# A change to a kernel

A Trainium2 kernel in raw Bass. Each change is traced through the code before it is run; then its result is given, and at the end why.

## The inputs

From the reference program:

~~~python
D_MODEL = 1024
BATCH = 1
SEQ = 512
DEPTH = 2
GRID_W = 64
CTX_LEN = 256
N_MOD = 9
D_FF = 2816
MACARON = 0.5
A_HEADS = 8
QK_NOPE = 64
QK_ROPE = 32
V_DIM = 64
Q_RANK = 384
KV_RANK = 256
A_WIDTH = A_HEADS * V_DIM
ATTN_SCALE = 1.0 / math.sqrt(QK_NOPE + QK_ROPE)
ROPE_BASE = 10000.0
Q_BLOCK = 128
CHUNK = 128
B_GROUPS = 4
B_GROUP_CH = 128
B_WIDTH = B_GROUPS * B_GROUP_CH
OFF_KV = Q_RANK
OFF_KR = Q_RANK + KV_RANK
OFF_B = OFF_KR + QK_ROPE
IN_E = OFF_B + 2 * B_WIDTH
CONV_W = 31
LN_EPS = 1e-5
RMS_EPS = 1e-6
ALPHA = (2 * DEPTH) ** 0.25
BETA = (8 * DEPTH) ** -0.25
N_EVEN = (DEPTH + 1) // 2
N_ODD = DEPTH // 2
_first_inputs = first_inputs
_narrow_inputs = first_inputs
DEPTH_2 = 1
GLA_HEADS = 4
GLA_DK = 128
GLA_DV = 128
GLA_RANK = 16
GLA_TAU = 16.0
GLA_CHUNK = 16
DIL_PATTERNS = ((128, 1), (512, 4), (2048, 16))
DIL_GROUPS = 3
DIL_HEADS = 4
DIL_DH = 128
DIL_BLOCK = 128
N_GROUPS = 4
EXPERTS_PER_GROUP = 8
N_EXPERTS = N_GROUPS * EXPERTS_PER_GROUP
TOP_K = 2
def setup_inputs(seed=0):
    out = dict(first_inputs(seed))
    for name, value in second_inputs(seed + 1).items():
        if name != "x":
            out[name + "_2"] = value
    return out
def setup_inputs(seed=0):
    import zlib
    import numpy as np
    out = dict(_drawn_inputs(seed))
    spreads = {}
    factors = {'gla_out_norm_g_2': 3.579,
     'dil_q_norm_g_2': 8.0,
     'dil_k_norm_g_2': 8.0,
     'b_branch_gate_2': 8.0,
     'b_router_group_2': 6.793,
     'b_router_expert_2': 6.36,
     'norm2_g_2': 2.827}
    for name, (base, spread) in spreads.items():
        noise = np.random.default_rng([zlib.crc32(name.encode()), seed]).standard_normal(out[name].shape)
        drawn = base * np.exp(spread * noise) if base else spread * noise
        out[name] = jnp.asarray(drawn.astype(out[name].dtype))
    for name, factor in factors.items():
        out[name] = (out[name] * factor).astype(out[name].dtype)
    return out
~~~

## The kernel

This version passes the check below. Parts that the changes do not touch are left out, as marked.

~~~python
import math
from contextlib import ExitStack
import concourse.bass as bass
from concourse import mybir
P = 128
ACT = mybir.ActivationFunctionType
ALU = mybir.AluOpType
AXX = mybir.AxisListType.X
F32 = mybir.dt.float32
F32R = mybir.dt.float32r
U32 = mybir.dt.uint32
I32 = mybir.dt.int32
D = 1024
KD = D // P
S = 512
C = 256
T0 = S + C
ST = S // P
# ... lines 19 to 33 left out
GH = 4
# ... lines 35 to 37 left out
GROUPS = 3
# ... lines 39 to 44 left out
BLOCK = 32
# ... lines 46 to 49 left out
COLUMN = {}
# ... lines 51 to 66 left out
    def __init__(self, layer, first, count, conds, early=False):
        self.layer, self.first, self.count, self.conds, self.early = layer, first, count, conds, early
# ... lines 69 to 215 left out
        at = (1 - r % 2) * D + (r // 2) * 256 + i * 512
# ... lines 217 to 248 left out
def load_and_modulate(k, chosen, gate_rows):
    nc, a, W = k.nc, k.a, k.weights
    NT = T0 // P
    with ExitStack() as st:
        sb = lambda n, shape, dt=F32: st.enter_context(nc.sbuf_tensor(n, shape, dt))
# ... lines 254 to 269 left out
        turned = lambda j: half((4, 5, 7)[j % 3])
# ... lines 271 to 305 left out
        def _(pe):
# ... lines 307 to 317 left out
            def product(n):
                for piece in range(2):
                    pe.wait_ge(s_lo, 2 * n + piece + 1)
                    for part, w in enumerate((w_hi, w_lo)):
                        for q in range(2 * piece, 2 * piece + 2):
                            kk, r = (n, q) if n < KD else (2 * (n - KD) + q // 2, 4 + q % 2)
                            ins = pe.matmul(half(r), cond4[:, kk, :], w[:, n % 2, 512 * q:512 * q + 512],
                                            start=kk == 0 and part == 0, stop=kk == KD - 1 and part == 1)
                    ins.then_inc(s_done, 1)
# ... lines 327 to 427 left out
        for at, width in halves:
# ... lines 429 to 433 left out
        self.k, self.partial, self.conds, self.spare = k, partial, conds, spare
# ... lines 435 to 449 left out
def ffn_stage(k, name, l, s, idx, segments, extra=None, norm=None, gate=None):
# ... lines 451 to 456 left out
    with ExitStack() as st:
        sb = lambda n, shape, dt: st.enter_context(nc.sbuf_tensor(f"{name}_{n}", shape, dt))
# ... lines 459 to 470 left out
        if extra:
            acc, turned = sb("modulation_acc", [P, conds, 256], F32), sb("modulation_turned", [P, conds, 256], F32)
# ... lines 473 to 586 left out
        def _(dve):
# ... lines 588 to 632 left out
            def scaled(kk):
# ... lines 634 to 678 left out
class Boundary:
    def __init__(self, k, st, name, ledger, columns, bufs, operand, keeps=True, **changed):
        sb = lambda n: st.enter_context(k.nc.sbuf_tensor(f"{name}_{n}", [P, KD], F32))
        self.k, self.ledger, self.gain, self.shift, self.source = k, ledger, *columns, k.X
        self.h_hi, self.h_lo = operand
        self.R, self.ssq, self.sq, self.z = bufs
        self.A, self.B, self.AG, self.AB = (sb(n) for n in ("scale", "shift", "alpha_gain", "alpha_shift"))
# ... lines 686 to 690 left out
        self.nth = ledger.norms
# ... lines 692 to 727 left out
    def act_root(self, act, u, nth=0):
        R = self.R[:, self.half(u)]
# ... lines 730 to 732 left out
        self.inc(act.activation(R, R, ACT.Exp, scale=-0.5), "root", u)
# ... lines 734 to 742 left out
        self.inc(dve.tensor_tensor(total, total, self.x(u, order[KD - 1]), ALU.add), "summed", u)
# ... lines 744 to 770 left out
        at = self.half(u)
# ... lines 772 to 778 left out
        self.inc(pool.tensor_tensor(total, self.x(u, order[0]) if j == 1 else total, self.x(u, order[j]), ALU.add), "summed", u)
# ... lines 780 to 791 left out
    def act_keep(self, act, kk):
        act.wait_ge(self.ledger.rescaled, self.kept_before + kk + 1)
        act.activation(self.k.X[:, kk, 0:S], self.k.X[:, kk, 0:S], ACT.Identity, scale=self.AG[:, kk:kk + 1],
                       bias=self.AB[:, kk:kk + 1]).then_inc(self.ledger.kept, 1)
    def wait_kept(self, eng):
        eng.wait_ge(self.ledger.kept, self.kept_before + KD)
class Modulated(Boundary):
    def __init__(self, k, st, name, ledger, l, idx, ln, bufs, operand, bias=None):
        super().__init__(k, st, name, ledger, [k.col[:, COLUMN[n] + ln:COLUMN[n] + ln + KD] for n in ("ln_g", "ln_b")], bufs, operand)
        self.mod, self.idx, self.bias = k.mod[l], idx, bias
    def columns(self, dve):
        link = lambda ins: chained(dve, self.ledger.chain, self.ledger.n, ins)
        j = 24 * self.idx
        shift, scale = self.mod[:, 0, j:j + 8], self.mod[:, 0, j + 8:j + 16]
# ... lines 806 to 843 left out
        self.inc(dve.tensor_tensor(self.z[:, kk % 4, :], self.x(u, kk), self.R[:, self.half(u)], ALU.mult), "scaled", u)
# ... lines 845 to 851 left out
        at = self.half(u)
# ... lines 853 to 893 left out
        at = self.half(u)
# ... lines 895 to 901 left out
HALF = S // 2
# ... lines 903 to 927 left out
    def __init__(self, k, st, name, l, s, idx, extra, bufs, base, partial=None):
# ... lines 929 to 936 left out
                        sem("product"), sem("hidden_hi"), sem("hidden_lo"), sem("scaled"), sem("added"))
# ... lines 938 to 966 left out
        first, chunks = 2 * self.extra.first, (FGS + 1) * self.A
# ... lines 968 to 975 left out
        bank = (Y if c >= n else U if c % 2 else G)
# ... lines 977 to 1091 left out
    def dve_add(self, dve, i, n, c, summed=False):
# ... lines 1093 to 1101 left out
        before = sum(extras_of(n, self.extra)[:c])
# ... lines 1103 to 1138 left out
        first = self.extra.first
# ... lines 1140 to 1223 left out
        self.bias, self.wdw, self.bdw = (norm_columns(k, n) for n in ("o_b_pw1", "o_w_dw", "o_b_dw"))
# ... lines 1225 to 1369 left out
        at = SLOT * (2, 0, 1)[c]
# ... lines 1371 to 1440 left out
    def __init__(self, nb, gate, order, bank, following, first=0, done=None, free=(4, 6), sums=(3, 4, 1), adds=None):
        self.nb, self.gate, self.order, self.bank, self.following, self.first = nb, gate, order, bank, following, first
# ... lines 1443 to 1576 left out
        self.nb, self.following, self.after, self.order = nb, following, after, [list(range(KD))] * 2
# ... lines 1578 to 1607 left out
        nb, after = self.nb, self.after
# ... lines 1609 to 1627 left out
        sb = lambda n, shape, dt=F32: st.enter_context(nc.sbuf_tensor(f"trunk_{n}", shape, dt))
# ... lines 1629 to 1636 left out
        at = [W.taken]
# ... lines 1638 to 1798 left out
    before = k.X[:, 0, 0:T] if m == 1 else k.x_sum[:, 0:T]
    dve.tensor_tensor(k.x_sum[:, 0:T], before, k.X[:, m, 0:T], ALU.add).then_inc(done, 1)
class Job:
    def __init__(self, pe, act=None, dve=None, chunk=None):
        self.pe, self.act, self.dve, self.chunk = pe, act, dve, chunk
class InputNorm:
    def __init__(self, k, st, segments, z, squares, idx):
        sb = lambda n, shape: st.enter_context(k.nc.sbuf_tensor(f"n00_{n}", shape, F32))
        self.k, self.segments, self.z, self.idx = k, segments, z, idx
        self.sq, self.ssq, self.R = *squares, sb("rstd", [P, T0])
        self.A, self.B = sb("scale", [P, 2, KD]), sb("shift", [P, 2, KD])
# ... lines 1810 to 1822 left out
        for at, n in halves:
# ... lines 1824 to 1835 left out
    def act(self, act):
# ... lines 1837 to 1843 left out
        act.activation(self.R[:], self.R[:], ACT.Ln).then_inc(self.s_root, 1)
        act.wait_ge(self.s_root, 1)
        act.activation(self.R[:], self.R[:], ACT.Exp, scale=-0.5).then_inc(self.s_root, 1)
    def act_hi(self, act, x_hi, done):
        act.wait_ge(self.s_cols, 1)
        for i, (which, at, n, kk) in enumerate(self.steps()):
            act.wait_ge(self.s_z, i + 1)
            act.activation(x_hi[:, kk, at:at + n], self.z[:, kk % 2, at:at + n], ACT.Identity, bias=self.B[:, which, kk:kk + 1]).then_inc(done, 1)
    def dve_columns(self, dve):
        n = [0]
        link = lambda ins: chained(dve, self.s_chain, n, ins)
        gain, shift = (self.k.col[:, COLUMN[x]:COLUMN[x] + KD] for x in ("ln_g", "ln_b"))
# ... lines 1856 to 1879 left out
        which, at, n, kk = self.steps()[i]
# ... lines 1881 to 1885 left out
        for i, (which, at, n, kk) in enumerate(self.steps()):
# ... lines 1887 to 1901 left out
class Parts:
    def __init__(self, k, st, name, *sources, width=S, norm=None, ready=None, loaded=None):
        sb = lambda n, shape: st.enter_context(k.nc.sbuf_tensor(f"{name}_{n}", shape, F32R))
# ... lines 1905 to 1924 left out
    def chunk(self, kt=KD, cols=256):
# ... lines 1926 to 1950 left out
    def narrow_product(self, chunk, col=0, width=S):
        x_hi, x_lo, _ = self.rhs[0]
        n = self.cols[chunk]
        def pe_part(pe, bank, s):
            for kk in range(self.rows[chunk]):
                self.wait_chunk(pe, s, chunk, kk)
                at = slice(kk * n + col, kk * n + col + P)
                ins = split_product(pe, bank, self.w_hi[:, chunk % 2, at], self.w_lo[:, chunk % 2, at],
                                    x_hi[:, kk, :], x_lo[:, kk, :], self.halves(width), kk == 0, kk == self.rows[chunk] - 1)
            return ins
        return pe_part
    def token_jobs(self, dve, act=lambda t: None):
# ... lines 1963 to 1971 left out
        def part(t):
            def pe_part(pe, bank, s):
                if t == 0:
                    self.wait_chunk(pe, s, chunks[0], 0)
                    j = s.now
                    for u in range(ST):
                        if u:
                            s.bank_free(pe, j + u)
                        rows(pe, s.bank(j + u), u, 0)
                    self.wait_chunk(pe, s, chunks[1], 0)
                return rows(pe, bank, t, 1)
# ... lines 1983 to 1995 left out
    def product(self, chunk, m, source=0, first=False, width=S):
        x_hi, x_lo, at = self.rhs[source]
        kt = self.rows[chunk]
        hi, lo = (wide(w[:, chunk % 2, :], 256, kt) for w in (self.w_hi, self.w_lo))
        def pe_part(pe, bank, s):
            for kk in range(kt):
                self.wait_chunk(pe, s, chunk, kk)
                if first and source == 0 and self.loads:
                    pe.wait_ge(s.x_loads[kk // 2], 32)
                elif first and self.norm:
                    pe.wait_ge(s.x_lo, kt + kk + 1)
                elif first and (source or not self.ready):
                    pe.wait_ge(s.x_lo, at + kk + 1)
                ins = split_product(pe, bank, hi[:, kk, m * P:(m + 1) * P], lo[:, kk, m * P:(m + 1) * P],
                                    x_hi[:, kk, :], x_lo[:, kk, :], self.halves(width), kk == 0, kk == kt - 1)
            return ins
        return pe_part
def product_stage(k, name, jobs, used=(), pool=None, dve_first=None, dve_last=None, loads=(), pe_needs_loads=True, parts=None, later_loads=(), tail=None, ahead=0, behind=0):
# ... lines 2014 to 2020 left out
    with ExitStack() as st:
# ... lines 2022 to 2031 left out
        s.link = lambda eng, ins: chained(eng, s.chain, s.n_chain, ins)
        s.act_chain, n_act_chain = sem("act_chain"), [0]
        s.link_act = lambda act, ins: chained(act, s.act_chain, n_act_chain, ins)
        s.acts_before = lambda j: count(by_act, j)
        s.dves_before = lambda j: count(by_dve, j)
# ... lines 2037 to 2066 left out
        def _(sp):
            for dst, src in loads:
                sp.dma_start(dst, src).then_inc(s.load, 16)
            for dst, src, landed in later_loads:
                sp.dma_start(dst, src).then_inc(landed, 16)
# ... lines 2072 to 2123 left out
        def _(dve):
# ... lines 2125 to 2141 left out
            for j, job in enumerate(jobs):
                if job.dve:
                    nth = count(by_dve, j) - 1
                    if nth >= 2:
                        dve.wait_ge(s.dve, nth - 1)
# ... lines 2147 to 2155 left out
        if pool or norm or (parts and parts.loads):
            @block.gpsimd
            def _(gp):
                for n, dst, src in parts.loads if parts else ():
                    gp.dma_start(dst, src).then_inc(s.x_loads[n], 16)
# ... lines 2161 to 2164 left out
def feature_product(k, rhs, segments, weights, rows=P, cols=0, kt=KD, at_row=0):
    def pe_part(pe, bank, s):
        w = weights(pe)
        for kk in range(kt):
            for at, n in segments:
                ins = pe.matmul(bank[at_row:at_row + rows, at:at + n], w[:, kk, cols:cols + rows], rhs[:, kk, at:at + n],
                                start=kk == 0, stop=kk == kt - 1)
        return ins
# ... lines 2173 to 2180 left out
def token_product(k, lhs, t, halves, n=512):
    def pe_part(pe, bank, s):
        ws = [h(pe) for h in halves]
        for kk in range(KD):
            ins = pe.matmul(bank[:, 0:n], lhs[:, kk, t * P:(t + 1) * P], ws[kk // 4][:, kk % 4, 0:n],
                            start=kk == 0, stop=kk == KD - 1)
        return ins
    return pe_part
def even_mixer(k, room):
    nc, a = k.nc, k.a
    BOTH = [(0, 0, S), (1, S, C)]
    with ExitStack() as st:
        sb = lambda n, shape: st.enter_context(nc.sbuf_tensor(n, shape, F32))
# ... lines 2194 to 2207 left out
        with ExitStack() as inner:
# ... lines 2209 to 2220 left out
            def norm_job(x, squares, rstd, kt, n, width, gain, after):
                def pe_part(pe, bank, s):
                    pe.wait_ge(s.act, s.acts_before(after))
                    for kk in range(kt):
                        for at, w in parts.halves(n):
                            ins = pe.matmul(bank[:, at:at + w], k.ones[:], squares[:, kk, at:at + w], start=kk == 0, stop=kk == kt - 1)
                    return ins
# ... lines 2228 to 2230 left out
                def scale(dve, bank, s):
# ... lines 2232 to 2260 left out
            def gained(dve, bank, s):
                dve.wait_ge(s_sgu, 32)
                dve.wait_ge(s.dve, s.dves_before(gate_at + 1))
# ... lines 2264 to 2266 left out
            def shifted(dve, bank, s):
                dve.wait_ge(s.dve, s.dves_before(gate_at + 2))
# ... lines 2269 to 2271 left out
            def gelu(m):
                def act_part(act, bank, s):
                    if m == 0:
                        act.wait_ge(s.out, 5)
                    if m == 1:
                        act.wait_ge(s.dve, s.dves_before(gate_at))
# ... lines 2278 to 2286 left out
        sb = lambda n, shape: outer.enter_context(nc.sbuf_tensor(n, shape, F32))
        AB = room[:, 0:KD * S].rearrange("p (k t) -> p k t", k=KD)
# ... lines 2289 to 2294 left out
def even_heads(k, QT, KT, V, AB, CQ, CKV, KR, UT, VT, WS, BS, rope, swap, loaded):
    nc, a = k.nc, k.a
    QUAD = HEADS // 2
    with ExitStack() as st:
        sb = lambda n, shape: st.enter_context(nc.sbuf_tensor(n, shape, F32))
        WST, t1, QR = sb("WST", [P, 4, P]), sb("rot", [P, 2, S]), sb("q_rope", [P, 2, S])
        jobs = []
        def rotate(x, lo, hi, slot):
            def dve_part(dve, bank, s):
                s.link(dve, dve.tensor_tensor(t1[lo:hi, slot, :], bank[lo:hi, 0:S], rope[lo:hi, 1, :], ALU.mult))
                s.link(dve, dve.tensor_tensor(x, x, rope[lo:hi, 0, :], ALU.mult))
                return dve.tensor_tensor(x, x, t1[lo:hi, slot, :], ALU.add)
# ... lines 2307 to 2310 left out
        jobs.append(Job(swap_key, dve=rotate(KR[NOPE:QK, 0, 0:S], NOPE, QK, 0)))
        def columns(weights, x, segments, kt, at):
            def pe_part(pe, bank, s):
                w = weights(pe)
                for kk in range(kt):
                    for lo, n in segments:
                        ins = pe.matmul(bank[:, lo:lo + n], w[:, kk, at:at + P], x[:, kk, lo:lo + n], start=kk == 0, stop=kk == kt - 1)
                return ins
            return pe_part
        def turn_query(r, after):
            def pe_part(pe, bank, s):
                pe.wait_ge(s.act, s.acts_before(after))
                return pe.matmul(bank[:, 0:S], swap[:], QR[:, r, :], start=True, stop=True)
# ... lines 2324 to 2344 left out
        for h in range(0, HEADS, 2):
            def keys_out(act, bank, s, h=h):
                pair_out(KT, h, T0)(act, bank, s)
                r = h // QUAD
                act.wait_ge(s.dve, s.dves_before(rotated[r]))
# ... lines 2350 to 2369 left out
        jobs.append(Job(turn, act=lambda act, bank, s: act.activation(WST[:].rearrange("p g i -> p (g i)"), bank[:, 0:512], ACT.Copy)))
        turned = len(jobs)
        for c in range(ST):
            def mix(pe, bank, s, c=c):
                if c == 0:
                    pe.wait_ge(s.act, s.acts_before(turned))
# ... lines 2376 to 2389 left out
def latent_attention(k, QT, KT, V, AB, P_hi, P_lo):
# ... lines 2391 to 2393 left out
    with ExitStack() as st:
        sb = lambda n, shape: st.enter_context(nc.sbuf_tensor(n, shape, F32))
# ... lines 2396 to 2398 left out
        s_sc, s_mx, s_nm, s_exp, s_ri, s_pa, s_pd, s_t, s_hi, s_lo, s_pv, s_low, s_o = (
            sem("scores"), sem("max"), sem("negmax"), sem("exp"), sem("rinv"), sem("probs_act"), sem("probs_dve"), sem("turned"),
# ... lines 2401 to 2456 left out
        def _(dve):
            def top(n):
                dve.wait_ge(s_sc, n + 1)
                dve.reduce_max(mx[:, n % 8:n % 8 + 1], k.PS[n % 2][:, 0:T0], AXX).then_inc(s_mx, 1)
# ... lines 2461 to 2496 left out
        def _(act):
# ... lines 2498 to 2504 left out
            def norm(n):
                act.wait_ge(s_ri, n + 1)
                act.activation(Pr(n), Pr(n), ACT.Copy, scale=ri[:, n % 8:n % 8 + 1]).then_inc(s_pa, 1)
# ... lines 2508 to 2532 left out
def second_block(k, room, out, stop):
    nc = k.nc
    k.h_dram = [nc.dram_tensor(f"normed_input{i}", (P, KD, S), F32R).ap() for i in range(2)]
    with ExitStack() as st:
        R, OG = (room[:, at:at + GH * S].rearrange("p (h t) -> p h t", h=GH) for at in (0, GH * S))
        with ExitStack() as early:
            alibi_room = early.enter_context(nc.sbuf_tensor("alibi_room", [P, 2 * KD * S], F32))
        with ExitStack() as inner:
# ... lines 2541 to 2551 left out
            more_q = inner.enter_context(nc.sbuf_tensor("dil_q", [P, GROUPS * GH - 5, S], F32))
            key = sb("dil_k")
            by_head = lambda x, n: [x[:, i, :] for i in range(n)]
            dil = dict(q=by_head(R, GH) + [k.x_sum[:, 0:S]] + by_head(more_q, GROUPS * GH - 5),
                       k=by_head(key[:].rearrange("p g h t -> p (g h) t"), GROUPS * GH), v=sb("dil_v"))
            dilated_projection(k, operand, dil, tail)
            dilated_scores(k, dil, alibi_room, OA)
# ... lines 2559 to 2571 left out
        self.before = {g: sb(f"decay_before_in_{g}", [P, N]) for g in self.LEVELS}
# ... lines 2573 to 2599 left out
def linear_attention(k, operand, R, OG, tail):
    nc, a = k.nc, k.a
    with ExitStack() as st:
        sb = lambda n, shape: st.enter_context(nc.sbuf_tensor(n, shape, F32))
        Q, K, V = sb("gq", [P, GH, S]), sb("gk", [P, GH, S]), sb("gv", [P, ST, S])
        Z, KE = sb("gz", [P, GH, S]), sb("gk_to_end", [P, GH, S])
        q_quad, k_quad = sb("gq_quads", [P, GH, HALF]), sb("gk_quads", [P, GH, HALF])
# ... lines 2607 to 2612 left out
        with ExitStack() as inner:
# ... lines 2614 to 2616 left out
            jobs.append(Job(parts.narrow_product(w), chunk=w,
# ... lines 2618 to 2620 left out
            for h in range(GH):
                def decay(pe, bank, s, h=h):
                    if h == 0:
                        pe.wait_ge(s.load, 16 * s.n_loads)
                        pe.wait_ge(s.act, s.acts_before(lowrank - 1))
                    return pe.matmul(bank[:, 0:S], WA[0:GC, h * P:(h + 1) * P], LR[0:GC, :], start=True, stop=True)
                jobs.append(Job(decay, act=lambda act, bank, s, h=h: act.activation(E[:, h, :], bank[:, 0:S], ACT.Abs, bias=b(h)),
                                dve=lambda dve, bank, s, h=h: dve.tensor_scalar(Z[:, h, :], bank[:, 0:S], b(h), None, ALU.add)))
            query_job = len(jobs)
            def summed(h):
                def dve_part(dve, bank, s):
                    if h == 0:
                        dve.wait_ge(s.dve, s.dves_before(query_job - 1))
                    s.link(dve, dve.scalar_tensor_tensor(E[:, h, :], Z[:, h, :], 0.0, E[:, h, :], ALU.min, ALU.subtract))
                    s.link(dve, dve.tensor_tensor_scan(Z[:, h, :], reset[:], E[:, h, :], 0.0, ALU.mult, ALU.add))
                    z = by_chunk(Z[:, h, :])
                    return dve.tensor_tensor(by_chunk(KE[:, h, :]), z[:, :, GC - 1:GC].broadcast_to([P, NCH, GC]), z, ALU.subtract)
                return dve_part
            def exponentials(act, s, h):
                act.wait_ge(s.dve, s.dves_before(query_job + h))
                act.activation(KE[:, h, :], KE[:, h, :], ACT.Exp, scale=1.0 / GLA_TAU)
                s.link_act(act, act.activation(E[:, h, :], Z[:, h, :], ACT.Exp, scale=-1.0 / GLA_TAU))
                act.activation(Z[:, h, :], Z[:, h, :], ACT.Exp, scale=1.0 / GLA_TAU)
            def query(h):
                def act_part(act, bank, s):
                    if h == 0:
                        act.wait_ge(s.act, s.acts_before(query_job - 1))
                        s.link_act(act, act.activation(to_rows(E), to_rows(E), ACT.Exp, scale=-1.0))
                        act.activation(to_rows(E), to_rows(E), ACT.Ln, bias=1.0)
                    else:
                        exponentials(act, s, h - 1)
                    return act.activation(Q[:, h, :], bank[:, 0:S], ACT.Copy, scale=P ** -0.5)
# ... lines 2653 to 2659 left out
            def levels(h):
                def dve_part(dve, bank, s):
                    link = lambda ins: s.link(dve, ins)
                    if h == 0:
                        decays.dve_products(dve, link, Z)
                    dve.tensor_tensor(Q[:, h, :], Z[:, h, :], Q[:, h, :], ALU.mult)
                    link(dve.tensor_tensor(KE[:, h, :], KE[:, h, :], K[:, h, :], ALU.mult))
                    link(dve.tensor_tensor(K[:, h, :], E[:, h, :], K[:, h, :], ALU.mult))
                    dve.tensor_tensor(by_chunk(E[:, h, :]), by_chunk(KE[:, h, :]), decays.every(decays.behind[8], h), ALU.mult)
                    dve.tensor_tensor(by_chunk(Z[:, h, :]), by_chunk(Q[:, h, :]), decays.every(decays.before[8], h), ALU.mult)
                    for g, q, kk in ((2, q_pair, k_pair), (4, q_quad, k_quad)):
                        tokens = lambda x: x.rearrange("p (n c i) -> p n c i", c=g, i=GC)
                        among = lambda x, u: x.rearrange("p (n u c i) -> p n u c i", u=2, c=g, i=GC)[:, :, u, :, :]
                        dve.tensor_tensor(tokens(q[:, h, :]), among(Q[:, h, :], 1), decays.of(decays.before[g], h, g, 1), ALU.mult)
                        ins = dve.tensor_tensor(tokens(kk[:, h, :]), among(KE[:, h, :], 0), decays.of(decays.behind[g], h, g, 0), ALU.mult)
                    return ins
                return dve_part
            for of_act, of_dve in ((query, summed), (key, levels)):
                for h in range(GH):
                    if h % 2 == 0:
                        w = parts.chunk()
                    jobs.append(Job(parts.product(w, h % 2), chunk=w, act=of_act(h), dve=of_dve(h)))
# ... lines 2682 to 2689 left out
class ScanTail:
    def __init__(self, k, OG):
        self.k, self.first, self.OG = k, None, OG
        self.s_sum, self.s_ln, self.s_exp, self.s_gated, self.s_done = (k.sem(f"gs_{n}") for n in ("sums", "logs", "roots", "gated", "scaled"))
# ... lines 2694 to 2697 left out
    def act_log(self, act, t):
        act.wait_ge(self.s_sum, ST if t >= 2 else t + 1)
        act.activation(self.rs(t), self.sums(t).rearrange("p (h t) -> p h t", t=P), ACT.Ln, scale=1.0 / P, bias=self.k.rms_eps[:]).then_inc(self.s_ln, 1)
    def act_root(self, act, t):
        act.wait_ge(self.s_ln, t + 1)
        act.activation(self.rs(t), self.rs(t), ACT.Exp, scale=-0.5).then_inc(self.s_exp, 1)
# ... lines 2704 to 2720 left out
def gla_scan(k, parts, V, of_tile, masks, R, OG, tail):
    nc = k.nc
    N = ST * GH
    gain = norm_columns(k, "gla_out_norm_g_2")(0)
    with ExitStack() as st:
        sb = lambda n, shape: st.enter_context(nc.sbuf_tensor(f"gs_{n}", shape, F32))
        KET, AT, SS = sb("k_to_end_turned", [P, ST - 1, S]), sb("att", [P, 3, 2, P]), sb("states", [P, GH, 2, P])
        sq = sb("squares", [P, 2, GH, P])
        tail.first = sb("first_roots", [P, 2, GH, P])
        sem = lambda n: k.sem(f"gs_{n}")
        s_turn, s_ket, s_att, s_mask, s_kv, s_st, s_o, s_oc = (
            sem("turned"), sem("turned_copied"), sem("att"), sem("masked"), sem("kv"), sem("states"), sem("out"), sem("copied"))
# ... lines 2733 to 2743 left out
        def _(pe):
# ... lines 2745 to 2779 left out
            def sums(t):
# ... lines 2781 to 2783 left out
                pe.matmul(tail.sums(t), k.ones[:], sq[:, t % 2, :, :].rearrange("p h t -> p (h t)"), start=True, stop=True).then_inc(s_sum, 1)
# ... lines 2785 to 2798 left out
        def _(act):
            def turned(t):
                act.wait_ge(s_turn, t + 1)
                act.activation(KET[:, t, :], TURN, ACT.Copy).then_inc(s_ket, 1)
            def square(t):
# ... lines 2804 to 2806 left out
                act.activation(sq[:, t % 2, :, :], heads(OG, t), ACT.Square).then_inc(s_sq, 1)
            turned(0)
            for n in range(N):
                t, h = divmod(n, GH)
                if h == 1 and t + 1 < ST - 1:
                    turned(t + 1)
# ... lines 2813 to 2822 left out
        def _(dve):
            def gated(t):
                dve.wait_ge(s_sq, t + 1)
                dve.scalar_tensor_tensor(heads(OG, t), heads(OG, t), gain, heads(R, t), ALU.mult, ALU.mult).then_inc(s_gated, 1)
# ... lines 2827 to 2830 left out
                    dve.wait_ge(s_o, n - 2)
                dve.tensor_tensor(AT[:, n % 3, :, :], A(n).rearrange("p (w q) -> p w q", w=2), masks[:], ALU.mult).then_inc(s_mask, 1)
                if t < ST - 1:
                    dve.wait_ge(s_kv, n + 1)
                    if t:
                        dve.wait_ge(s_st, n - GH + 1)
                        dve.wait_ge(s_o, n - GH + 1)
                        ins = dve.scalar_tensor_tensor(SS[:, h, (t + 1) % 2, :], SS[:, h, t % 2, :], of_tile[:, h * ST + t:h * ST + t + 1], KV(n),
                                                       ALU.mult, ALU.add)
                    else:
                        ins = dve.tensor_copy(SS[:, h, 1, :], KV(n))
                    ins.then_inc(s_st, 1)
                if h == 2 and t:
                    gated(t - 1)
            tail.dve_scaled(dve, 0)
            tail.dve_scaled(dve, 1)
            gated(ST - 1)
            dve.wait_ge(s_gated, ST)
def dilated_projection(k, operand, dil, tail):
    nc, a = k.nc, k.a
    w = a["w_in_2"][0]
    with ExitStack() as st:
        sb = lambda n, shape: st.enter_context(nc.sbuf_tensor(n, shape, F32))
        parts = Parts(k, st, "d_in", ready=operand)
        spare = k.X[:, :, S:].rearrange("p (n u) t -> p n u t", u=2)
# ... lines 2856 to 2883 stand in the diff
                pe.wait_ge(s.act, s.acts_before(projected - 1))
                return pe.matmul(by_halves(bank[:, 0:S]), k.ones[:], sq(i), start=True, stop=True)
            def root(act, bank, s):
                if nth >= 2:
                    act.wait_ge(s.dve, s.dves_before(scaled[nth - 2]))
                s.link(act, act.activation(rms(nth), by_halves(bank[:, 0:S]), ACT.Ln, scale=1.0 / P, bias=k.rms_eps[:]))
                return act.activation(rms(nth), rms(nth), ACT.Exp, scale=-0.5)
            def scale(dve, bank, s):
                x = by_halves(dst[g * GH + m])
                return dve.scalar_tensor_tensor(x, x, gain, rms(nth), ALU.mult, ALU.mult)
            jobs.append(Job(pe_part, act=root, dve=scale))
        i, pending = 0, None
        for g in range(GROUPS):
            for dst, name in ((dil["q"], "dil_q_norm_g_2"), (dil["k"], "dil_k_norm_g_2")):
                for m in range(4):
# ... lines 2899 to 2910 stand in the diff
def dilated_scores(k, dil, shared, OA):
    nc = k.nc
    N = GH * ST
    keys = [[list(range(max(0, t - 1), t + 1)), list(range(t + 1)), list(range(t + 1))] for t in range(ST)]
    tiles = [[(g, kt) for g in range(GROUPS) for kt in keys[t][g]] for t in range(ST)]
    lumps = [-(-len(x) // 4) for x in tiles]
    first_lump = [sum(lumps[m % ST] for m in range(n)) for n in range(N + 1)]
    with ExitStack() as st:
        sb = lambda n, shape: st.enter_context(nc.sbuf_tensor(n, shape, F32))
        bias = shared[:, 0:ALIBI].rearrange("p (g h t) -> p g h t", g=GROUPS, h=GH)
        SC, PT = sb("dil_scores", [P, 3, 10 * P]), sb("dil_turned", [P, 2, 10 * P])
        mx, neg, rs, ri, rqs = sb("dmx", [P, 3]), sb("dneg", [P, 3]), sb("drs", [P, 3]), sb("dri", [P, 3]), sb("drq", [P, GROUPS * GH * ST])
        sem = lambda n: k.sem(f"ds_{n}")
        s_root, s_rq, s_sc, s_bias, s_mx, s_nm, s_exp, s_ri, s_p, s_t, s_c, s_o, s_oc = (
            sem("root"), sem("rq"), sem("scores"), sem("biased"), sem("max"), sem("negmax"), sem("exp"), sem("rinv"), sem("probs"),
            sem("turned"), sem("copied"), sem("out"), sem("out_copied"))
        s_alibi = [sem(f"alibi{h}") for h in range(GH)]
        block = st.enter_context(nc.Block())
        @block.sync
        def _(sp):
            for h in range(GH):
                sp.dma_start(bias[:, :, h, :], k.a["k_alibi"].rearrange("g h p c -> h p g c")[h]).then_inc(s_alibi[h], 16)
        B = lambda j: k.PS[j % 4 // 2][:, 512 * (j % 2):512 * (j % 2) + 512]
        T = lambda j: k.PS[2][:, 512 * (j % 2):512 * (j % 2) + 512]
        O = lambda n: k.PS[3][:, 512 * (n % 2):512 * (n % 2) + P]
        @block.tensor
        def _(pe):
            def scores(n):
                h, t = divmod(n, ST)
                for g in range(GROUPS):
                    j = GROUPS * n + g
# ... lines 2942 to 2946 left out
                    pe.matmul(B(j)[:, 0:kn * P], dil["q"][g * GH + h][:, t * P:(t + 1) * P], dil["k"][g * GH + h][:, k0 * P:(k0 + kn) * P],
# ... lines 2948 to 2958 left out
            def output(n, c):
# ... lines 2960 to 2963 left out
                for i, (g, kt) in enumerate(tiles[t][4 * c:4 * c + 4]):
                    x = 4 * c + i
                    ins = pe.matmul(O(n), dil["v"][:, g, kt, h * P:(h + 1) * P], PT[:, n % 2, x * P:(x + 1) * P],
# ... lines 2967 to 2984 left out
        def _(dve):
# ... lines 2986 to 2988 left out
            def score(n):
# ... lines 2990 to 2995 left out
                for g in range(GROUPS):
                    w = len(keys[t][g]) * P
                    dve.wait_ge(s_sc, GROUPS * n + g + 1)
                    r = (g * GH + h) * ST + t
                    dve.scalar_tensor_tensor(SC[:, n % 3, at:at + w], B(GROUPS * n + g)[:, 0:w], rqs[:, r:r + 1],
                                             bias[:, g, h, S - w:S], ALU.mult, ALU.add).then_inc(s_bias, 1)
                    at += w
                dve.wait_ge(s_bias, GROUPS * (n + 1))
                dve.reduce_max(mx[:, n % 3:n % 3 + 1], SC[:, n % 3, 0:at], AXX).then_inc(s_mx, 1)
# ... lines 3005 to 3022 left out
        def _(act):
            def expo(n):
# ... lines 3025 to 3028 left out
                act.activation(SC[:, n % 3, 0:w], SC[:, n % 3, 0:w], ACT.Exp, bias=neg[:, n % 3:n % 3 + 1],
# ... lines 3030 to 3042 left out
            act.activation(rqs[:], k.PS[3][:, 512:512 + GROUPS * GH * ST], ACT.Ln, scale=1.0 / P, bias=k.rms_eps[:]).then_inc(s_root, 1)
            act.wait_ge(s_root, 1)
            act.activation(rqs[:], rqs[:], ACT.Exp, scale=-0.5).then_inc(s_root, 1)
# ... lines 3046 to 3054 left out
def merge_branches(k, OG, OA, MX):
    nc = k.nc
    b = norm_columns(k, "b_branch_gate_2")
    with ExitStack() as st:
        sb = lambda n, shape: st.enter_context(nc.sbuf_tensor(n, shape, F32))
        G, t1 = sb("branch_gates", [P, 2, 2, S]), sb("branch_tmp", [P, 2, S])
        parts = Parts(k, st, "merge", (OG, GH), (OA, GH), loaded=k.h_dram)
        jobs, gate_job = [], {}
        for c in range(4):
            pair = (2 * c, 2 * c + 1)
            for x in range(2):
                w = parts.chunk()
                for m in pair:
                    def gate(act, bank, s, m=m, x=x):
                        if m >= 2:
                            act.wait_ge(s.dve, 4 * (m // 2 - 1) + m % 2 + 2 * x + 1)
                        return act.activation(G[:, m % 2, x, :], bank[:, 0:S], ACT.Sigmoid, bias=b(KD * x + m))
                    gate_job[m, x] = len(jobs)
                    jobs.append(Job(parts.product(w, m % 2, first=m == 0 and x == 0), act=gate, chunk=w))
            for x in range(2):
                w = parts.chunk(GH)
                for m in pair:
                    def mix(dve, bank, s, m=m, x=x):
                        dve.wait_ge(s.act, s.acts_before(gate_job[m, x]))
# ... lines 3079 to 3082 left out
                    jobs.append(Job(parts.product(w, m % 2, 1 + x, first=m == 0), dve=mix, chunk=w))
# ... lines 3084 to 3090 left out
        sb = lambda n, shape, dt=F32: st.enter_context(nc.sbuf_tensor(n, shape, dt))
# ... lines 3092 to 3101 left out
CHUNKS = 6
# ... lines 3103 to 3112 left out
def project_and_route(k, MX, XR, XG, gates, last_gates, pairs, ids, tokens):
    nc, a, W = k.nc, k.a, k.weights
    gain = norm_columns(k, "norm2_g_2")
    LG = NG + EXPERTS
    with ExitStack() as st:
        sb = lambda n, shape, dt=F32: st.enter_context(nc.sbuf_tensor(n, shape, dt))
# ... lines 3119 to 3122 left out
        before, eid, gid = sb("rt_before", [P, P]), sb("rt_expert_ids", [P, EXPERTS]), sb("rt_gid", [P, EXPERTS])
# ... lines 3124 to 3140 left out
        s_whi, s_wlo, s_xhi, s_xlo, s_out, s_add, s_xg, s_sq, s_sum, s_ss, s_var, s_root, s_rt = (
            sem("w_hi"), sem("w_lo"), sem("x_hi"), sem("x_lo"), sem("projected"), sem("added"), sem("gained"), sem("squared"),
            sem("square_sum"), sem("sums"), sem("variance"), sem("log"), sem("root"))
        s_ld, s_lt, s_t, s_ca, s_lg, s_ch, s_act, s_rk, s_rows, s_iota, s_gn, s_slot, s_ids = (
            sem("load"), sem("logits_t"), sem("turned"), sem("rows_copied"), sem("logits"), sem("chain"), sem("act"), sem("ranks"),
# ... lines 3146 to 3148 left out
        bank = lambda m: k.PS[m % 4][:, 0:512]
# ... lines 3150 to 3173 left out
        def _(pe):
# ... lines 3175 to 3200 left out
            for t in range(ST):
                at = slice(t * P, (t + 1) * P)
                pe.matmul(SUMS[:, t:t + 1], squares[:, 0, at], k.ones[:, 0:1], start=True, stop=False)
                ins = pe.matmul(SUMS[:, t:t + 1], squares[:, KD - 1, at], k.ones[:, 0:1], start=False, stop=True)
# ... lines 3205 to 3229 left out
        def _(act):
# ... lines 3231 to 3244 left out
            for m in range(KD):
                act.wait_ge(s_add, m + 1)
                act.activation(MX[:, m, :], k.X[:, m, 0:S], ACT.Copy, scale=gain(m)).then_inc(s_xg, 1)
# ... lines 3248 to 3251 left out
            act.activation(rstd[:], rstd[:], ACT.Ln).then_inc(s_root, 1)
            act.wait_ge(s_root, 1)
            act.activation(rstd[:], rstd[:], ACT.Exp, scale=-0.5).then_inc(s_rt, 1)
            act.wait_ge(s_rt, 1)
            for j in range(2 * ST):
                t, half = divmod(j, 2)
                act.wait_ge(s_t, j + 1)
                act.activation(HR[:, t, :].rearrange("p (b k a) -> p b k a", b=KD, k=KD)[:, :, 4 * half:4 * half + 4, :],
                               TURN(j).rearrange("p (k a b) -> p b k a", k=4, b=KD), ACT.Copy, scale=rstd[:, t:t + 1]).then_inc(s_ca, 1)
# ... lines 3261 to 3383 left out
def experts(k, XR, XG, pairs, ids, tokens, gates, last_gates, out):
    nc = k.nc
    raw, landed = k.raw, k.raw_landed
    with ExitStack() as st:
        sb = lambda n, shape, dt=F32: st.enter_context(nc.sbuf_tensor(n, shape, dt))
# ... lines 3389 to 3418 left out
        nth = lambda m, u, c: m * (2 * CHUNKS) + (CHUNKS * u + c + 1)
        @block.sync
        def _(sp):
            def loads(m, u, chunks):
                for c in chunks:
                    sp.wait_ge(s_lo, nth(m, u - 1, c))
# ... lines 3425 to 3432 left out
            sp.wait_ge(s_lo, nth(n, 1, UP[1]))
# ... lines 3434 to 3491 left out
        def _(pe):
# ... lines 3493 to 3504 left out
            def up(bank, m, u, c, count=1, slot=None, first=0):
                pe.wait_ge(s_lo, nth(m, u, c))
# ... lines 3507 to 3519 left out
            def down(m, u, c):
                pe.wait_ge(s_lo, nth(m, u, c))
# ... lines 3522 to 3580 left out
        def _(act):
            act.sem_inc(s_ya, 1)
            def chunk_hi(m, u, c, count=1, slot=None, used=None):
# ... lines 3584 to 3588 left out
                elif not isinstance(m, int) or m or u:
                    act.wait_ge(s_mm, nth(m, u, c - 3))
                act.activation(w_hi[:, slot, :], raw[c], ACT.Copy).then_inc(s_hi, count)
            def turned_x(m, u):
                act.wait_ge(s_xt, m * 2 + (u + 1))
                if not isinstance(m, int) or m or u > 1:
                    act.wait_ge(s_mm, nth(m, u - 2, UP[1]))
                act.activation(x_hi[:, u % 2, :, :], XP[:].rearrange("p (k s) -> p k s", k=KD), ACT.Copy).then_inc(s_xh, 1)
            def silu(m, u):
                act.wait_ge(s_mm, nth(m, u, GATE[1]))
# ... lines 3599 to 3601 left out
            def turned_h(m, u):
                act.wait_ge(s_ht, m * 2 + u)
                act.wait_ge(s_mm, nth(m, u - 1, DOWN[1]))
                act.activation(h_hi[:].rearrange("p f s -> p (f s)"), HP, ACT.Copy).then_inc(s_hh, 1)
            def rows_out(m, u):
                act.wait_ge(s_mm, nth(m, u, DOWN[1]))
# ... lines 3608 to 3645 left out
            act.wait_ge(s_mm, nth(n, 2, DOWN[1]))
# ... lines 3647 to 3650 left out
        def _(dve):
            dve.sem_inc(s_hl, 1)
            def chunk_lo(m, u, c, count=1, slot=None):
                dve.wait_ge(s_hi, nth(m, u, c))
# ... lines 3655 to 3660 left out
            def hidden(m, u):
                dve.wait_ge(s_silu, m * 2 + (u + 1))
                dve.wait_ge(s_mm, nth(m, u, UP[1]))
# ... lines 3664 to 3770 left out
def shape_constants():
# ... lines 3772 to 3788 left out
    bias = np.zeros((GROUPS, GH, P, S), f)
# ... lines 3790 to 3820 left out
~~~

## The check

Each version is built for the chip and then run in the instruction-level simulator with its race detector on. The run must end, and the outputs must be finite and agree with the reference within bounds. A version can fail by a data race, a semaphore race, a deadlock, NaN or inf, wrong values, a read of memory that it has not written, or a refusal by the build. The simulator fills memory that was never written with NaN and refuses most reads of bytes that still belong to an earlier tile. The race detector takes semaphore waits and drains, with what follows from them, as order. Queue order serves between TensorE's matmuls and transposes, except in the row-tile case below; on another engine it does not order a compute instruction's write after an earlier compute instruction's read, whatever the distance. It also counts as data races, when nothing orders them, two engines on one PSUM bank and 32-partition quadrant, reads included; two matmuls from different row tiles of one tiling mode into one bank and quadrant; and two Pool instructions in which different Q7 cores both read or both write the same 16 partitions, the cores being counted from each operand's start partition. A wait on an engine's compute instruction covers its earlier compute instructions. Most reads of SBUF or PSUM bytes last written under another tensor's name are refused, padding included.

## Change 1, to the kernel above

~~~diff
--- before.py
+++ after.py
@@ -2856,28 +2856,44 @@
         sq = lambda i: spare[:, i % 2, :, :]
         rms = lambda i: spare[:, 2 + i % 2, :, :]
         by_halves = lambda x: x.rearrange("p (u t) -> p u t", u=2)
-        jobs, summed, scaled = [], [], []
+        jobs, summed, scaled = [], {}, []
+        turned, partial = k.x_sum[:, S:S + HALF], sb("dil_partial_sums", [P, GROUPS * GH, ST, P // BLOCK])
+        queries = []
+        def squares_summed(i, head):
+            def dve_part(dve, bank, s):
+                for u in range(2):
+                    s.link(dve, dve.transpose(turned, sq(i)[:, u, :]))
+                    ins = dve.tensor_reduce(partial[:, head, 2 * u:2 * u + 2, :], turned.rearrange("p (t b c) -> p t b c", t=2, c=BLOCK), AXX, ALU.add)
+                    if u == 0:
+                        s.link(dve, ins)
+                return ins
+            return dve_part
+        def fold(pe, bank, s):
+            pe.wait_ge(s.dve, s.dves_before(queries[-1]))
+            for b in range(P // BLOCK):
+                ins = pe.matmul(k.PS[3][b * BLOCK:(b + 1) * BLOCK, 512:512 + GROUPS * GH * ST].rearrange("p (h t) -> p h t", t=ST),
+                                k.fold[:], partial[:, :, :, b], start=True, stop=True)
+            return ins
+        projected = {}
         def project(i, g, m, dst, gain, w):
             def split_off(act, bank, s):
-                if i >= 2:
+                if i - 2 in summed:
                     act.wait_ge(s.out, summed[i - 2] + 1)
+                elif i >= 2:
+                    act.wait_ge(s.dve, s.dves_before(projected[i - 2]))
                 act.activation(sq(i), by_halves(bank[:, 0:S]), ACT.Square)
                 if dst is dil["q"]:
                     return act.activation(dst[g * GH + m], bank[:, 0:S], ACT.Copy, scale=gain)
                 return act.activation(dst[g * GH + m], bank[:, 0:S], ACT.Copy)
+            projected[i] = len(jobs)
+            if dst is dil["q"]:
+                queries.append(len(jobs))
+                jobs.append(Job(parts.product(w, m % 2, first=not jobs), act=split_off, dve=squares_summed(i, g * GH + m), chunk=w))
+                return None
             jobs.append(Job(parts.product(w, m % 2, first=not jobs), act=split_off, chunk=w))
             return len(jobs)
         def norm(i, g, m, dst, gain, projected):
-            summed.append(len(jobs))
-            if dst is dil["q"]:
-                def pe_part(pe, bank, s):
-                    pe.wait_ge(s.act, s.acts_before(projected - 1))
-                    for t in range(ST):
-                        at = 512 + (g * GH + m) * ST + t
-                        ins = pe.matmul(k.PS[3][:, at:at + 1], sq(i)[:, t // 2, (t % 2) * P:(t % 2 + 1) * P], k.ones[:, 0:1], start=True, stop=True)
-                    return ins
-                jobs.append(Job(pe_part))
-                return
+            summed[i] = len(jobs)
             nth = len(scaled)
             scaled.append(len(jobs))
             def pe_part(pe, bank, s):
@@ -2899,12 +2915,13 @@
                     if m % 2 == 0:
                         w = parts.chunk()
                     gain = norm_columns(k, name)(g)
-                    now = (i, g, m, dst, gain, project(i, g, m, dst, gain, w))
+                    at = project(i, g, m, dst, gain, w)
                     if pending:
                         norm(*pending)
-                    pending = now
+                    pending = (i, g, m, dst, gain, at) if dst is dil["k"] else None
                     i += 1
             jobs += parts.token_jobs(lambda t, g=g: lambda dve, bank, s: dve.tensor_copy(dil["v"][:, g, t, :], bank[:, 0:S]))
+        jobs.append(Job(fold))
         norm(*pending)
         product_stage(k, "d_in", jobs, used=[0, 4, 6, 10, 12, 16], parts=parts, tail=tail, ahead=5, behind=5)
 ALIBI = GROUPS * GH * S
~~~

### Trace

1. Diff, line by line.
   - `summed` becomes a dict. `turned` is the view `k.x_sum[:, S:S + HALF]`, `partial` is a new `[P, 12, 4, 4]` tensor, and `queries` and `projected` are new.
   - `squares_summed` is a DVE part with two trips of transpose and reduce. It reads `sq(i)`, writes and reads `turned`, and writes `partial`.
   - `fold` issues four matmuls into PSUM `k.PS[3]`, columns 512:560, one per 32 partitions.
   - `split_off` gains a wait on `s.dve`. Query jobs gain a DVE part, and the four one-column matmuls per query head in `norm` go away.
   - The loop keeps `pending` for keys only. `Job(fold)` goes before the last `norm`.

2. Is the arithmetic right?
   - `sq(i)[:, u, :]` is [128, 256]. The DVE transposes 32×32 blocks, so partition 32a+r, column 32c+q receives feature 32a+q of token 32c+r.
   - The view "p (t b c)" with t=2, c=32 gives b=4. The reduce sums 32 features for token 256u+128t+32b+r, into `partial[32a+r, head, 2u+t, b]`.
   - The fold for b must sum over a and place token row r at partition 32b+r, column head*4+t. With `k.fold` as four stacked 32×32 identities that is exact.
   - The consumer indexes `r = (g * GH + h) * ST + t`, and head = `g * GH + m`, so the columns agree.
   - `k.fold`'s definition is not among the printed lines, so its content stays open.

3. Is the fold legal?
   - Each output is 32×48 fp32, 192 bytes within one bank, starting at partition 0, 32, 64 or 96. The contraction uses all 128 rows.
   - These are different column tiles of one row tile. The Trainium skill's page on PSUM says that different column tiles may access one bank at disjoint partitions; only different row tiles may not.
   - Each matmul has `start=True, stop=True` in its own quadrant, so clearing written-bits in one leaves the others alone.

4. Does the fold see every partial?
   - It waits `s.dves_before(queries[-1])`. The count is inclusive, because `nth = count(by_dve, j) - 1` is the zero-based number of job j.
   - A wait on a DVE instruction covers its earlier ones, so all 12 heads are covered. The norm of i=23, still pending, does not touch `partial`.

5. Are `sq` slots safe to overwrite?
   - i=2 follows query i=0: 0 is not in `summed`, so ACT waits for the DVE part of job `projected[0]`. That covers both transposes of `sq(0)`.
   - i=6 follows key i=4: it waits `s.out >= summed[4] + 1`. `norm(4)` is appended after the project of 5 and before that of 6.
   - i=8 is a query while `pending` still holds 7. It waits norm 6, appended after project 7. i=9 waits norm 7, appended just after project 8.
   - Every awaited job precedes its waiter in the list, so no cycle appears here. The dict is filled before any closure runs.

6. Does the DVE see ACT's squares?
   - The generic wait lies in the left-out part of the DVE loop. The old `scale` reads `rms(nth)`, which the same job's `root` writes, with no wait of its own, so the loop must supply ACT-before-DVE within a job. The new DVE part relies on that too.

7. Order inside one head.
   - Trip u=0: `s.link(dve, dve.transpose(turned, ...))`, then the reduce, linked because `u == 0`.
   - Trip u=1: the linked transpose overwrites `turned` after the first reduce has been waited for. Then comes the second reduce, which is not linked; it is returned, and its completion goes to `s.dve`.
   - So the last reader of `turned` in each head has only `s.dve` to report it.

8. Is that last reduce ordered before the next head's first transpose?
   - `turned` has no slot index; every head uses the same 256 columns.
   - Jobs 0, 1, 2, 3 are the queries of group 0, with no norm between them since `pending` is None.
   - Job 1 has nth=1, so `if nth >= 2` gives no wait. Job 2 has nth=2 and waits `s.dve >= 1`, which covers job 0 only. Job 3 waits for 2, covering jobs 0 and 1. In general job nth waits for jobs up to nth-2, never nth-1.

9. Does another path close it?
   - Job 1's transpose depends on ACT's `split_off(1)`. For i=1 that has no DVE wait; for i=2 and i=3 it waits for i-2, again one head too early.
   - ACT depends on job 1's matmuls. They use the same weight chunk as job 0 (`if m % 2 == 0: w = parts.chunk()`), whose low parts job 0's own matmuls already needed, so they cannot report job 0's reduce.
   - The DVE loop lines between `dve.wait_ge(s.dve, nth - 1)` and the end of the loop are left out. Passing code indicates that they do not wait for the previous job: `summed(0)` writes `dve.wait_ge(s.dve, s.dves_before(query_job - 1))` and `gained` waits similarly. Other temporaries, such as `rms` and `t1`, have two slots, matching a wait two jobs back.

10. Does DVE queue order serve?
   - The check states that queue order outside TensorE does not order a write after an earlier read. Head n's second reduce reads `turned` and head n+1's first transpose writes it with no semaphore between them. It is an access pair, not a matter of timing.

11. Remaining places.
   - `partial` is 768 bytes per partition, which is small. Its slices are disjoint per head and wholly written before the fold.
   - `turned` starts at column S, beside query 4's `k.x_sum[:, 0:S]`; they do not overlap.
   - Inputs and outputs of the transpose all start at partition 0.
   - The key path of `norm` keeps its ACT wait on `projected - 1`.

12. Forecast. The values come out right and the fold is legal, provided `k.fold` is the stacked identity. The fault met first is the single `turned` buffer: from job 1 on, a transpose overwrites it with no wait on the previous head's final reduce. A data race on SBUF is expected. The doubt that remains is a wait in the unprinted loop lines.

Verdict before the run: it fails with a data race (chance of passing: 13 in 100).

### Result

The version deadlocked.

~~~text
DeadlockException: Deadlock detected!
simulate(): machine quiescent with 15 timeline(s) still parked — deadlock:
  Core 0: DVE waits for ACT, ACT waits for DVE.
  The program has branches, so an instruction said to be still to come may never run.
  Core 0: DVE is stuck at I-21893 (TensorReduce, kernel.py:2866): d_in_chain (Sem133) is 1 and must be >= 13. ACT I-21
~~~

## Trying a fix

The message has DVE at the `TensorReduce` of line 2866: `d_in_chain` is 1 and must be >= 13. The ACT part is cut. `root` calls `s.link(act, ...)`, so its 12 key norms likely raise the shared `s.n_chain` to 12 while ACT is written out. DVE's first linked `transpose` then becomes number 13, but at run time it makes the first increment. The other 12 belong to later ACT work, which waits for DVE through `s.dves_before(projected[i - 2])`. The change set this off with `s.link(dve, dve.transpose(...))`. ACT needs its own chain, `s.link_act`; moving `root` does that in one line, and no other printed `s.link` passes ACT. Step 8's reuse of `turned` also needs a wait for the previous DVE job.

~~~diff
--- before.py
+++ after.py
@@ -2862,4 +2862,6 @@
         def squares_summed(i, head):
             def dve_part(dve, bank, s):
+                if head:
+                    dve.wait_ge(s.dve, s.dves_before(projected[i]) - 1)
                 for u in range(2):
                     s.link(dve, dve.transpose(turned, sq(i)[:, u, :]))
@@ -2903,5 +2905,5 @@
                 if nth >= 2:
                     act.wait_ge(s.dve, s.dves_before(scaled[nth - 2]))
-                s.link(act, act.activation(rms(nth), by_halves(bank[:, 0:S]), ACT.Ln, scale=1.0 / P, bias=k.rms_eps[:]))
+                s.link_act(act, act.activation(rms(nth), by_halves(bank[:, 0:S]), ACT.Ln, scale=1.0 / P, bias=k.rms_eps[:]))
                 return act.activation(rms(nth), rms(nth), ACT.Exp, scale=-0.5)
             def scale(dve, bank, s):
~~~

Each chain now has one engine, so DVE's first link asks for 1 and ACT's norms count alone. The new wait asks for every earlier DVE job, none of which depends on the waiting one, and orders `turned` between heads. Risks remain in unprinted lines: the content of `k.fold`, another user of `k.x_sum[:, S:S + HALF]` in the tail, and the generic waits of the job loop. They weigh less than the exact match of 13. Chance of passing: 84 in 100.

The patched version passed the check.

The run confirms that the deadlock is gone and the values agree; the patched version was not run on a chip. Both hunks went in together, so no run shows that the wait on `turned` was needed. It orders more than `turned` asks at heads 4, 5, 8 and 9, where DVE jobs stand between the queries, but gives up no part of the change. That ACT is built before DVE is a guess at left-out lines that the number bears out.

## Why change 1 failed

A wait must not demand increments that can only follow it. The rule comes from the code: `s.link` numbers its waits in the order in which the engines' parts are built, whoever calls it. Before the change only ACT's `root` used it among the printed parts of this stage, so build order and run order agreed. A chip would hang too: the Trainium skill's page on debugging hangs names unsatisfiable semaphore waits as a cause.

The trace in hindsight. Step 7 quoted `s.link(dve, dve.transpose(turned, ...))` and took the link as order within DVE. It never asked which semaphore and count the call shares. The unchanged `s.link(act, ...)` in `root` was not visited for this, although `s.link_act`, with its own `n_act_chain`, stands next to `s.link` in the printed code. If DVE were built first, its three links for each of 12 query heads would make ACT's first root wait for 37 (not run), so either order locks.

Step 5's "no cycle appears here" holds for the `s.out` and `s.dve` targets alone; the chain wait inside job 0 closes a cycle, likely with ACT's i=2 wait.

Steps 8 to 10 named a second fault, the reuse of `turned` without a wait on the previous head's last reduce. The deadlock comes first, so no run shows that race; the patched version orders that reuse for every head after the first. Step 12 ranked the race first because the chain was not counted. Its "from job 1 on" is also too wide. Before heads 4 and 8, three key norms and four value jobs with DVE parts stand between the queries. Before heads 5 and 9 the norm of the pending key does. There the wait two DVE jobs back already covers the previous head's last reduce.

To carry over. When a change adds a chaining helper to a second engine's code, list every caller of that helper in the stage, and check whether they share one semaphore and one build-time count: numbers given in build order can demand increments that come only later at run time.
